# A change to a kernel

A Trainium2 kernel in raw Bass. Each change is traced through the code before it is run; then its result is given, and at the end why.

## The inputs

From the reference program:

~~~python
D_MODEL = 2048
BATCH = 1
SEQ = 512
DEPTH = 1
CHUNK = 64
EPS = 1e-6
POOL_WINDOWS = (2, 4, 8, 16)
POOL_GROUPS = len(POOL_WINDOWS)
POOL_WIDTH = D_MODEL // 4
POOL_GC = POOL_WIDTH // POOL_GROUPS
CONV_WIDTH = D_MODEL // 4
CONV_K = 3
ATTN_HEADS = 8
HEAD_DIM = D_MODEL // 16
ATTN_WIDTH = ATTN_HEADS * HEAD_DIM
IDX_HEADS = 8
IDX_DIM = 64
TOPK_MAX = 256
QBLOCK = 128
N_BRANCH = 3
D_FF = 4 * D_MODEL
COL_SIZES = (
    POOL_WIDTH,
    CONV_WIDTH,
    CONV_WIDTH,
    CONV_WIDTH,
    ATTN_WIDTH,
    ATTN_WIDTH,
    ATTN_WIDTH,
    IDX_HEADS * IDX_DIM,
    IDX_DIM,
    IDX_HEADS,
    N_BRANCH * D_MODEL,
)
IN_WIDTH = sum(COL_SIZES)
kernel_name = "hybrid_pool_conv_dsa_block"
_drawn_inputs = setup_inputs
def setup_inputs(seed: int = 0) -> dict:
    key = jax.random.key(seed)
    ks = jax.random.split(key, 16)
    f32 = jnp.float32
    def nrm(k, shape, fan_in):
        return jax.random.normal(k, shape, f32) * (fan_in ** -0.5)
    return {
        "x": jax.random.normal(ks[0], (BATCH, SEQ, D_MODEL), f32),
        "norm1": 1.0 + 0.02 * jax.random.normal(ks[1], (DEPTH, D_MODEL), f32),
        "w_in": nrm(ks[2], (DEPTH, D_MODEL, IN_WIDTH), D_MODEL),
        "pool_w": nrm(ks[3], (DEPTH, POOL_GROUPS, POOL_GC, POOL_GC), POOL_GC),
        "pool_scale": 1.0 + 0.02 * jax.random.normal(ks[4], (DEPTH, POOL_WIDTH), f32),
        "conv_w": nrm(ks[5], (DEPTH, CONV_K, CONV_WIDTH), CONV_K),
        "q_gain": 1.0 + 0.02 * jax.random.normal(ks[6], (DEPTH, HEAD_DIM), f32),
        "k_gain": 1.0 + 0.02 * jax.random.normal(ks[7], (DEPTH, HEAD_DIM), f32),
        "w_pool_out": nrm(ks[8], (DEPTH, POOL_WIDTH, D_MODEL), POOL_WIDTH),
        "w_conv_out": nrm(ks[9], (DEPTH, CONV_WIDTH, D_MODEL), CONV_WIDTH),
        "w_attn_out": nrm(ks[10], (DEPTH, ATTN_WIDTH, D_MODEL), ATTN_WIDTH),
        "w_o": nrm(ks[11], (DEPTH, D_MODEL, D_MODEL), D_MODEL),
        "norm2": 1.0 + 0.02 * jax.random.normal(ks[12], (DEPTH, D_MODEL), f32),
        "w_ff1": nrm(ks[13], (DEPTH, D_MODEL, D_FF), D_MODEL),
        "w_ff2": nrm(ks[14], (DEPTH, D_FF, D_MODEL), D_FF),
    }
def setup_inputs(seed=0):
    import zlib
    import numpy as np
    out = dict(_drawn_inputs(seed))
    spreads = {}
    factors = {'pool_scale': 7.006, 'q_gain': 8.0, 'k_gain': 8.0, 'norm2': 3.559}
    for name, (base, spread) in spreads.items():
        noise = np.random.default_rng([zlib.crc32(name.encode()), seed]).standard_normal(out[name].shape)
        drawn = base * np.exp(spread * noise) if base else spread * noise
        out[name] = __import__('jax').numpy.asarray(drawn.astype(out[name].dtype))
    for name, factor in factors.items():
        out[name] = (out[name] * factor).astype(out[name].dtype)
    return out
~~~

## The kernel

This version passes the check below. Parts that the changes do not touch are left out, as marked.

~~~python
from contextlib import ExitStack
import concourse.bass as bass
from concourse import mybir
F32 = mybir.dt.float32
F32R = mybir.dt.float32r
ALU = mybir.AluOpType
ACT = mybir.ActivationFunctionType
P = 128
COLS = 256
UK = 2
SLOTS = 4
RAWS = 4
PREFETCH = 3
XG_AHEAD = 4
SQ_AT = 3
# ... lines 16 to 22 stand in the diff
POOL_WINDOWS = (2, 4, 8, 16)
# ... lines 24 to 27 left out
IDX_DIM = 64
# ... lines 29 to 33 left out
def build(nc, xT, x, cst_dram, w_in, pool_w, w_po, w_co, w_ao, w_o, w_f1, w_f2, out):
    D, S = xT.shape
    FF = w_f1.shape[1]
    KT = D // P
    TT = S // P
    TOPK = min(TOPK_MAX, S // 4)
    HD = D // 16
# ... lines 41 to 49 left out
    KIW = IDX_DIM + IDX_HEADS
# ... lines 51 to 56 left out
    u_b, u_w = u_g, u_g + 4 * KT
    F1_PAIRS = FF // (2 * COLS)
    assert FF == 4 * D and F1_PAIRS == 16
    ctx = ExitStack()
    with ctx:
        base = -(-nc.sbuf_base // 32) * 32
        def at(name, shape, dt, offset):
            return nc.alloc_sbuf_tensor_at(name, shape, dt, offset=base + offset)
        KB = 1024
        act_hi = at("act_hi", [P, KT, S], F32R, 0)
        act_lo = at("act_lo", [P, KT, S], F32R, 32 * KB)
        BR = 64 * KB
# ... lines 69 to 105 left out
        sf = [[at(f"sf{h}_{n}", [P, 2, 4, 2 * P], F32R, 8 * o * KB) for n, o in enumerate(pages)]
              for h, pages in enumerate(((3, 8, 10, 20, 6, 7, 2), (0, 21, 22, 14, 1, 12, 15)))]
        f_wh = [at(f"f_wh{i}", [P, 4 * COLS], F32R, o * 512) for i, o in enumerate((64, 80, 368, 395))]
        f_wl = [at(f"f_wl{i}", [P, 4 * COLS], F32R, o * 512) for i, o in enumerate((72, 88, 376, 403))]
# ... lines 110 to 115 stand in the diff
        piece_lo = [at(f"piece_lo{i}", [P, S], F32R, (146 + 4 * i) * KB) for i in range(4)]
# ... lines 117 to 121 left out
        h_dram = nc.dram_tensor("h_dram", (KT, P, S), F32, kind="Internal").ap()
        br_dram = nc.dram_tensor("br_dram", (KT, 2, P, S), F32, kind="Internal").ap()
# ... lines 124 to 129 stand in the diff
        w_lo = at("w_lo", [P, SLOTS, UK, COLS], F32R, R + 8 * KB)
        w_raw = at("w_raw", [P, RAWS, 2 * UK, COLS], F32, R + 16 * KB)
        T = 192 * KB
# ... lines 133 to 139 stand in the diff
        sq_lo = at("sq_lo", [P, 2, S], F32R, T)
# ... lines 141 to 172 left out
        main = ctx.enter_context(nc.psum_tensor("main", [P, 4, S], F32))
        aux = ctx.enter_context(nc.psum_tensor("aux", [P, 4, S], F32))
        def sem(name):
            return ctx.enter_context(nc.semaphore(name))
        raw_landed = [sem(f"raw_landed{i}") for i in range(RAWS)]
        hi_ready, lo_ready, unit_done = sem("hi_ready"), sem("lo_ready"), sem("unit_done")
# ... lines 179 to 187 left out
        st_cleared = sem("st_cleared")
# ... lines 189 to 210 left out
        x2_spilled = [sem(f"x2_spilled{i}") for i in range(3)]
        turned, a_ready, h2_mixed, h2_hi, h2_lo = (
# ... lines 213 to 219 stand in the diff
        f_spilled = [sem(f"f_spilled{i}") for i in range(PIECES)]
        block_landed = [sem(f"block_landed{i}") for i in range(6)]
        sum_copied, sum_paired, sum_stored = sem("sum_copied"), sem("sum_paired"), sem("sum_stored")
# ... lines 223 to 225 left out
        y_added, out_written = sem("y_added"), sem("out_written")
        dve_chain = sem("dve_chain")
        topk_done = sem("topk_done")
# ... lines 229 to 234 stand in the diff
        FIRST_G = [(n, g) for g in range(4) for n in (0, 5)] + [(1, g) for g in range(4)] + THEN
        FIRST_W = [(n, g) for gs in ((0, 1), (2, 3)) for n in ((0, 1, 5)) for g in gs] + THEN
        LAST = NORMAL[:20] + [(n, g) for n in (5, 6) for g in range(4)]
        SUMS = ([(0, g) for g in range(4)] + [(i, g) for g in range(4) for i in (2, 1)] + [(3, g) for g in range(4)])
# ... lines 239 to 246 left out
        K2 = 28 * 8 + 14 * F1_PAIRS
# ... lines 248 to 253 left out
            return J, G - G_BASE[J]
# ... lines 255 to 261 stand in the diff
        def block_of(J, n, g):
            k = order_of(J).index((n, g)) + (28 if J == 7 else 0)
# ... lines 264 to 281 left out
        def hi_at(J, k):
            return (g_wh if J < 6 else f_wh)[slot(k)]
        def lo_at(J, k):
# ... lines 285 to 290 stand in the diff
                    (0, 1), (6, 1), (1, 1), (4, 1), (5, 1), (2, 1), (3, 1))
# ... lines 292 to 295 left out
        X2_TURNS = ([(0, j, 1) for j in range(4)] + [(0, j, 0) for j in range(4)] + [(1, j, 1) for j in range(4)] +
# ... lines 297 to 305 stand in the diff
            return GS_MIXES.index((n, h)) + 1
# ... lines 307 to 310 left out
        def h2_at(n, h):
            return H2_SPLITS.index((n, h)) + 1
        def h2_mix_at(n, h):
            return H2_MIXES.index((n, h)) + 1
# ... lines 315 to 381 left out
        def unit(pe, g, j, kt0, last_kt, bank, hi, lo, width=COLS, banks=main):
# ... lines 383 to 415 left out
        def _(sp):
# ... lines 417 to 485 left out
            def load_group(G):
                J, r = phase_of(G)
                of = J if r >= 3 else J - 1
                if r < 3 and J == 1:
                    sp.wait_ge(f_lo, 24 + 2 * r)
                elif r >= 3 or J != 8:
                    product, total = LAST_READERS[r - 3]
                    sp.wait_ge(f_lo, k_of(of, *product) + 1)
                    sp.wait_ge(t_done, t_of(of, *total))
                if J < 6:
                    w, k1, n1 = w_in, 0, c_gate + (J % 3) * D + (J // 3) * S
                else:
                    w, k1, n1 = w_f2, (J - 8) // 2 * D, J % 2 * S
                for b, (block, g) in enumerate(GROUPS[r]):
                    r0 = k1 + (D // 2 if block in (21, 22) else 0) + 2 * g * P
                    c0 = n1 + (D // 2 if block in (12, 22) else 0)
                    sp.dma_start(group_at(J, G)[:, b], w[r0:r0 + 2 * P, c0:c0 + S].rearrange(
                        "(k p) c -> p k c", p=P)).then_inc(group_landed[G % 3], 16)
# ... lines 504 to 628 left out
            def spill_x2(it, v):
                for u in range(2):
                    c0 = v * (D // 2) + it * S
# ... lines 632 to 640 stand in the diff
            sp.wait_ge(sum_stored, sums_at(13))
            load_f1(0, 0, 0, 0)
            sp.wait_ge(f_lo, 28 * 7 + 24)
            load_t(0, f1x, 0, f1_landed[1])
            sp.wait_ge(y_added, 16)
# ... lines 646 to 659 left out
            def spill_f(o):
                q, idx = o // 7, o % 7
                sp.wait_ge(s_lo, o + 1)
                for hl, piece in ((0, piece_hi[o % PIECES]), (1, piece_lo[o % PIECES])):
                    sp.dma_start(f_dram[q // 4, S_SLOT[idx], hl, :, (q % 4) * S:(q % 4 + 1) * S],
                                 piece[:].bitcast(F32)).then_inc(f_spilled[o % PIECES], 16)
# ... lines 666 to 674 left out
            sp.wait_ge(f_lo, k_at(0, 1, 0) + 1)
            load_t(3, f1x, 0, f1_landed[2])
            for n, h in FIRST_PAIR[2:12]:
                sp.wait_ge(f_lo, k_at(0, n, h) + 1)
                if (n, h) == (0, 1):
# ... lines 680 to 726 stand in the diff
            load_group(G0 + 3)
# ... lines 728 to 762 left out
        def _(pe):
            H = (0, KT - 1)
            def score_product(n):
# ... lines 766 to 771 left out
# ... lines 772 to 780 stand in the diff
# ... lines 781 to 916 left out
            def granule(J, n, g):
# ... lines 918 to 947 left out
                if g == 0 and J == 6:
# ... lines 949 to 952 left out
                    if n == 3:
                        pe.wait_ge(y_added, 1)
                    if n == 2:
                        pe.wait_ge(y_added, 2)
# ... lines 957 to 969 stand in the diff
                        pe.wait_ge(y_added, y0 + 1)
                    if n == 2:
                        pe.wait_ge(y_added, y0 + 2)
# ... lines 973 to 979 stand in the diff
# ... lines 980 to 1037 left out
            for idx, (n, g) in enumerate(order_of(7)):
# ... lines 1039 to 1047 left out
                if idx == 23:
# ... lines 1049 to 1108 stand in the diff
                for n, g in order_of(J):
                    granule(J, n, g)
        @block.scalar
        def _(act):
            act.wait_ge(st_cleared, 1)
# ... lines 1114 to 1441 left out
            for idx, (n, g) in enumerate(order_of(7)):
# ... lines 1443 to 1460 left out
                if idx == 27:
# ... lines 1462 to 1469 stand in the diff
                if n == 3:
                    act.wait_ge(f1_landed[3][h], 16 * (q + 1))
# ... lines 1472 to 1513 stand in the diff
            def hi_s(q, idx):
                o = 7 * q + idx
                if o >= PIECES:
                    act.wait_ge(f_spilled[o % PIECES], 32 * (o // PIECES))
                if idx < 3:
                    act.wait_ge(f_squared, 4 * q + 3)
                else:
                    act.wait_ge(s_mixed, 4 * q + {3: 1, 4: 2, 5: 3, 6: 4}[idx])
# ... lines 1522 to 1540 stand in the diff
            hi1(0, 2, 0)
# ... lines 1542 to 1554 left out
            hi1(0, 1, 1)
            square_x2(1, 2)
# ... lines 1557 to 1565 stand in the diff
            def load_s(c, n, freed):
                for s in range(PIECES):
                    act.wait_ge(f_spilled[s], 32 * ((28 * (c + 1) - s + PIECES - 1) // PIECES))
                act.wait_ge(g_done, freed)
                for h in range(2):
                    act.dma_start(sf[h][n].rearrange("p l k c -> p l (k c)").bitcast(F32),
                                  f_dram[c, n, :, :, h * 2 * S:(h + 1) * 2 * S].rearrange("l p c -> p l c")
# ... lines 1573 to 1591 stand in the diff
                        load_s(c + 1, (4, 3, 2)[idx - 23], K2 + 28 * it + 20)
# ... lines 1593 to 1597 left out
        def _(dve):
            chain = Chain(dve, dve_chain)
            def scale_of_tokens():
# ... lines 1601 to 1606 left out
# ... lines 1607 to 1613 stand in the diff
                                         act_hi[:, kt, :].bitcast(F32), ALU.mult, ALU.subtract).then_inc(xg_lo, 1)
# ... lines 1615 to 1820 left out
            def lo2(J, n, g):
                k = k_of(J, n, g)
                dve.wait_ge(f_hi, k + 1)
                dve.tensor_tensor(lo_at(J, k)[:], source_of(J, n, g).rearrange("p k c -> p (k c)"),
                                  hi_at(J, k)[:].bitcast(F32), ALU.subtract).then_inc(f_lo, 1)
            def mix_t1(J, g):
                b11, b12 = landed(J, place_of(J, 0, g)), landed(J, first_12(J, g))
                if J == 1:
# ... lines 1829 to 1835 stand in the diff
            def mix_t3(J, g):
                b22, b12, dest = landed(J, place_of(J, 3, g)), landed(J, place_of(J, 4, g)), landed(J, place_of(J, 4, g))
                dve.tensor_tensor(dest, b22, b12, ALU.add).then_inc(t_done, 1)
# ... lines 1839 to 2177 left out
            for idx, (n, g) in enumerate(order_of(7)):
# ... lines 2179 to 2207 left out
                    lo_h2(5, 0)
# ... lines 2209 to 2234 stand in the diff
            def lo1(q, n, h):
                k = k_at(q, n, h)
                dve.wait_ge(f_hi, k + 1)
                dve.tensor_tensor(lo_at(8, k)[:], f1_source(q, n, h).rearrange("p k c -> p (k c)"),
                                  hi_at(8, k)[:].bitcast(F32), ALU.subtract).then_inc(f_lo, 1)
            def norm2():
# ... lines 2241 to 2252 left out
                chain.wait()
# ... lines 2254 to 2273 stand in the diff
                    dve.wait_ge(s_lo, 7 * q + 1)
                    ins = dve.tensor_tensor(cf[:, 1, :], cf[:, 3, :], cf[:, 1, :], ALU.subtract)
                elif i == 1:
                    dve.wait_ge(s_mixed, 4 * q + 1)
                    ins = dve.tensor_tensor(cf[:, 3, :], cf[:, 2, :], cf[:, 3, :], ALU.subtract)
                elif i == 2:
                    dve.wait_ge(s_lo, 7 * q + 4)
                    ins = dve.tensor_tensor(cf[:, 1, :], cf[:, 1, :], cf[:, 2, :], ALU.subtract)
                else:
                    dve.wait_ge(s_mixed, 4 * q + 3)
                    dve.wait_ge(s_lo, 7 * q + 2)
                    ins = dve.tensor_tensor(cf[:, 0, :], cf[:, 0, :], cf[:, 1, :], ALU.add)
                ins.then_inc(s_mixed, 1)
            def s_source(idx):
                return cf[:, (1, 0, 2, 1, 3, 1, 0)[idx], :]
            def lo_s(q, idx):
                o = 7 * q + idx
                dve.wait_ge(s_hi, o + 1)
# ... lines 2292 to 2315 stand in the diff
            add_w(7, 8)
# ... lines 2317 to 2343 left out
            dve.wait_ge(kept, 3)
            chain.step(dve.tensor_tensor(keeps[:, 1, :], keeps[:, 1, :], keeps[:, 2, :], ALU.subtract))
            dve.wait_ge(g_done, k_at(0, 3, 1) + 1)
            chain.wait()
# ... lines 2348 to 2360 stand in the diff
                bank = (aux, aux, main, aux, aux, aux, aux, main, main)[i]
                b0 = (2, 0, 2, 0, 0, 0, 2, 0, 2)[i]
                y = yb[it % 2][block]
                dve.wait_ge(g_done, K2 + 28 * it + (8 if i < 2 else 20 if i < 7 else 24 if it == 7 and i == 7 else 28))
# ... lines 2365 to 2452 left out
        def _(pool):
# ... lines 2454 to 2463 left out
            for n in range(14 + 3):
# ... lines 2465 to 2476 left out
                if 1 <= n < 15:
                    for kind, b in ((2, 3), (0, 1)):
                        pool.dma_start(sum_rows_of(n - 1, kind), block_rows(n - 1, b),
                                       accum_op=ALU.add).then_inc(sum_paired, 16)
                if 2 <= n < 16:
                    pool.dma_start(sum_rows_of(n - 2, 1), sum_rows_of(n - 2, 2),
                                   max_dma_last_dim=8 * S, accum_op=ALU.add).then_inc(sum_stored, 16)
# ... lines 2484 to 2489 stand in the diff
        return np.ascontiguousarray(a).reshape(-1, P).T
# ... lines 2491 to 2513 left out
~~~

## The check

Each version is built for the chip and then run in the instruction-level simulator with its race detector on. The run must end, and the outputs must be finite and agree with the reference within bounds. A version can fail by a data race, a semaphore race, a deadlock, NaN or inf, wrong values, a read of memory that it has not written, or a refusal by the build. The simulator fills memory that was never written with NaN and refuses most reads of bytes that still belong to an earlier tile.

## Change 1, to the kernel above

~~~diff
--- before.py
+++ after.py
@@ -16,7 +16,6 @@
 SQUARES_AT = 10
 SUMS_AT = 15
 SPREAD_AT = 18
-BEFORE_X = 13
 EPS = 1e-6
 MASKED = -1e36
 EMPTY = -3.0e38
@@ -110,6 +109,7 @@
         f1raw = [at(f"f1raw{i}", [P, 2, 4, COLS], F32, o * 512) for i, o in enumerate((176, 208, 427, 144))]
         f1x = at("f1x", [P, 2, 4, COLS], F32, 411 * 512)
         keeps = at("keeps", [P, 3, S], F32, 128 * KB)
+        kept_wide = [at(f"kept_wide{i}", [P, 2, S], F32, (128 + 4 * i) * KB) for i in range(2)]
         cf_low = at("cf_low", [P, 4, S], F32, 136 * KB)
         cf = cf_low[:, :, :]
         piece_hi = [at(f"piece_hi{i}", [P, S], F32R, (144 + 4 * i) * KB) for i in range(4)]
@@ -124,6 +124,7 @@
         s_dram = nc.dram_tensor("s_dram", (3, TT, P, D), F32, kind="Internal").ap()
         t_dram = nc.dram_tensor("t_dram", (4, 4, 4, P, 2 * S), F32, kind="Internal").ap()
         x2_dram = nc.dram_tensor("x2_dram", (TT, P, D), F32, kind="Internal").ap()
+        f1t_dram = nc.dram_tensor("f1t_dram", (F1_PAIRS, 2, 2, P, 4 * COLS), F32, kind="Internal").ap()
         f_dram = nc.dram_tensor("f_dram", (4, 7, 2, P, 4 * S), F32, kind="Internal").ap()
         R = 160 * KB
         w_hi = at("w_hi", [P, SLOTS, UK, COLS], F32R, R)
@@ -133,7 +134,6 @@
         cst = at("cst", [P, C_N], F32, T)
         poolw = at("poolw", [P, NW, P], F32, T + 1504)
         st = at("st", [P, 512], F32, T + 3552)
-        cleared = at("cleared", [P, S], F32R, BR + 60 * KB)
         T = T + 5600
         sq = at("sq", [P, 2, S], F32, T)
         sq_hi = at("sq_hi", [P, 2, S], F32R, T + 4096)
@@ -213,7 +213,7 @@
             sem("turned"), sem("a_ready"), sem("h2_mixed"), sem("h2_hi"), sem("h2_lo"))
         f1_landed = [[sem(f"f1_landed{i}_{h}") for h in range(2)] for i in range(4)]
         t_done, f_hi, f_lo, g_done = sem("t_done"), sem("f_hi"), sem("f_lo"), sem("g_done")
-        kept, c_added, f_relued, f_squared = sem("kept"), sem("c_added"), sem("f_relued"), sem("f_squared")
+        kept, c_read, c_added, f_relued, f_squared = sem("kept"), sem("c_read"), sem("c_added"), sem("f_relued"), sem("f_squared")
         s_mixed, s_hi, s_lo = sem("s_mixed"), sem("s_hi"), sem("s_lo")
         f21_added = sem("f21_added")
         PIECES = 4
@@ -229,6 +229,7 @@
         LATE_F = 6
         S_SLOT = (6, 5, 0, 1, 4, 2, 3)
         CH_ORDER = (0, 2, 1, 3)
+        HI_S_AT, LO_S_AT, MIX_S_AT = (5, 6, 7, 8, 9, 11, 13), (6, 7, 8, 9, 10, 12, 13), (6, 7, 10, 11)
         NORMAL = ([(n, g) for g in range(4) for n in (0, 1)] + [(n, g) for g in range(4) for n in (4, 3, 2)] +
                   [(n, g) for g in range(4) for n in (5, 6)])
         THEN = ([(4, g) for g in range(4)] + [(n, g) for g in range(4) for n in (3, 2)] + [(6, g) for g in range(4)])
@@ -255,7 +256,7 @@
         def k_of(J, n, g):
             return (28 * J if J < 8 else K2 + 28 * (J - 8)) + order_of(J).index((n, g))
         def t_of(J, i, g):
-            return (16 * (J - 1) if J < 8 else 200 + 16 * (J - 8)) + SUMS.index((i, g)) + 1
+            return (16 * (J - 1) if J < 8 else 140 + 16 * (J - 8)) + SUMS.index((i, g)) + 1
         def place_of(J, n, g):
             r, b = {0: (g, 0), 3: (4 + g, 0), 4: (4 + g, 1), 5: (8 + g // 2, g % 2)}[n]
             return G_BASE[J] + r, b
@@ -285,6 +286,7 @@
             return (g_wl if J < 6 else f_wl)[slot(k)]
         FIRST_PAIR = ((0, 0), (1, 0), (3, 0), (2, 0), (4, 0), (0, 1), (5, 0), (5, 1), (4, 1), (1, 1),
                       (2, 1), (3, 1), (6, 0), (6, 1))
+        PAIR_ORDER = (0, 5, 2, 1, 4, 3, 6)
         GS_SPLITS = ((1, 0), (1, 1), (4, 0), (4, 1), (2, 0), (3, 0), (2, 1), (3, 1))
         GS_MIXES = GS_SPLITS
         M_SPLITS = ((0, 0), (6, 0), (1, 0), (4, 0), (2, 0), (5, 0), (3, 0),
@@ -297,9 +299,20 @@
                     [(1, j, 0) for j in range(4)])
         X2_SQUARES = ((0, 3), (0, 0), (0, 1), (0, 2), (1, 1), (1, 3), (1, 0), (1, 2))
         def k_at(q, n, h):
-            return 28 * 8 + 14 * q + (2 * n + h if q else FIRST_PAIR.index((n, h)))
-        def t_at(q, i, h):
-            return 80 + 8 * (q - 1) + 2 * i + h + 1
+            return 28 * 8 + 14 * q + (2 * PAIR_ORDER.index(n) + h if q else FIRST_PAIR.index((n, h)))
+        def t_at(q, n, h):
+            return 80 + 4 * (q - 1) + {2: 0, 6: 2}[n] + h + 1
+        def f1_block(q, kk, nn, h):
+            r0, c0 = (8 * kk + 4 * h) * P, (q // 4) * D + nn * (D // 2) + (q % 4) * COLS
+            return w_f1[r0:r0 + 4 * P, c0:c0 + COLS].rearrange("(k p) c -> p k c", p=P)
+        def f1_table(q, i, h):
+            return f1t_dram[q, i, h].rearrange("p (k c) -> p k c", k=4)
+        def table_at(q, h):
+            return 32 * 14 + 32 * (2 * (q - 1) + h + 1)
+        def chain_banks(q):
+            return main[:, 2 * (q % 2):2 * (q % 2) + 2, :]
+        def kept_at(q, i):
+            return 4 * q + i if q else i + 1
         def gs_at(n, h):
             return GS_SPLITS.index((n, h)) + 1
         def gs_mix_at(n, h):
@@ -632,9 +645,10 @@
                     sp.dma_start(x2_dram[2 * u:2 * u + 2, :, c0:c0 + S].rearrange("t p c -> p t c"),
                                  yw[it][2 * u + v]).then_inc(x2_spilled[1 + v], 16)
             def load_f1(q, kk, nn, h):
-                r0, c0 = (8 * kk + 4 * h) * P, (q // 4) * D + nn * (D // 2) + (q % 4) * COLS
-                sp.dma_start(f1raw[2 * kk + nn][:, h], w_f1[r0:r0 + 4 * P, c0:c0 + COLS].rearrange(
-                    "(k p) c -> p k c", p=P)).then_inc(f1_landed[2 * kk + nn][h], 16)
+                sp.dma_start(f1raw[2 * kk + nn][:, h], f1_block(q, kk, nn, h)).then_inc(f1_landed[2 * kk + nn][h], 16)
+            def load_table(q, i, h):
+                sp.wait_ge(sum_paired, table_at(q, h))
+                sp.dma_start(f1raw[i][:, h], f1_table(q, i, h)).then_inc(f1_landed[i][h], 16)
             sp.wait_ge(g_done, k_of(7, 2, 3) + 1)
             def load_t(i, dest, h, landed):
                 sp.dma_start(dest[:, h], t_dram[3, i, h].rearrange("p (k c) -> p k c", k=4)).then_inc(landed[h], 16)
@@ -680,47 +694,53 @@
                     load_t(1, f1raw[0], 1, f1_landed[0])
                 elif n == 1:
                     load_t(3, f1x, 1, f1_landed[2])
-                else:
-                    load_f1(1, *{2: (0, 0), 3: (1, 1), 4: (0, 1), 5: (1, 0)}[n], h)
+                elif n == 4:
+                    load_table(1, 1, h)
+                else:
+                    load_f1(1, *{2: (0, 0), 3: (1, 1), 5: (1, 0)}[n], h)
             for q in range(1, F1_PAIRS - 1):
                 spills = [7 * (q - 1) + idx for idx in range(7)]
                 def spill_next():
                     if spills:
                         spill_f(spills.pop(0))
                 for h in range(2):
-                    sp.wait_ge(t_done, t_at(q, 0, h))
                     sp.wait_ge(f_lo, k_at(q, 0, h) + 1)
+                    load_table(q, 0, h)
+                spill_next()
+                for h in range(2):
+                    sp.wait_ge(t_done, t_at(q, 2, h))
+                    sp.wait_ge(f_lo, k_at(q, 1, h) + 1)
                     load_f1(q + 1, 0, 0, h)
                 spill_next()
+                for h in range(2):
+                    sp.wait_ge(f_lo, k_at(q, 4, h) + 1)
+                    load_table(q + 1, 1, h)
+                    spill_next()
+                for h in range(2):
+                    sp.wait_ge(t_done, t_at(q, 6, h))
+                    load_f1(q + 1, 1, 0, h)
                 spill_next()
                 for h in range(2):
                     sp.wait_ge(f_lo, k_at(q, 3, h) + 1)
-                    sp.wait_ge(t_done, t_at(q, 2, h))
                     load_f1(q + 1, 1, 1, h)
-                    if h:
-                        spill_next()
-                for h in range(2):
-                    sp.wait_ge(f_lo, k_at(q, 4, h) + 1)
-                    load_f1(q + 1, 0, 1, h)
-                    spill_next()
-                for h in range(2):
-                    sp.wait_ge(f_lo, k_at(q, 5, h) + 1)
-                    sp.wait_ge(t_done, t_at(q, 3, h))
-                    load_f1(q + 1, 1, 0, h)
-                    spill_next()
+                spill_next()
+                spill_next()
             q = F1_PAIRS - 1
             G0 = G_BASE[8]
-            sp.wait_ge(t_done, t_at(q, 0, 1))
-            sp.wait_ge(f_lo, k_at(q, 0, 1) + 1)
+            for h in range(2):
+                sp.wait_ge(f_lo, k_at(q, 0, h) + 1)
+                load_table(q, 0, h)
+            spill_f(7 * (q - 1))
+            sp.wait_ge(t_done, t_at(q, 2, 1))
+            sp.wait_ge(f_lo, k_at(q, 1, 1) + 1)
             load_group(G0)
-            for idx in range(2):
-                spill_f(7 * (q - 1) + idx)
+            spill_f(7 * (q - 1) + 1)
+            sp.wait_ge(f_lo, k_at(q, 4, 1) + 1)
+            load_group(G0 + 2)
+            spill_f(7 * (q - 1) + 2)
+            spill_f(7 * (q - 1) + 3)
             sp.wait_ge(f_lo, k_at(q, 3, 1) + 1)
             load_group(G0 + 1)
-            spill_f(7 * (q - 1) + 2)
-            spill_f(7 * (q - 1) + 3)
-            sp.wait_ge(f_lo, k_at(q, 4, 1) + 1)
-            load_group(G0 + 2)
             spill_f(7 * (q - 1) + 4)
             spill_f(7 * (q - 1) + 5)
             spill_f(7 * (q - 1) + 6)
@@ -772,9 +792,6 @@
                 lo_p = IDX_DIM * (h % 2)
                 pe.matmul(aux[:, n % 2, 0:P * (i + 1)], qiT[lo_p:lo_p + IDX_DIM, h // 2, i * P:(i + 1) * P],
                           kiT[lo_p:lo_p + IDX_DIM, 0:P * (i + 1)], start=True, stop=True).then_inc(score_mm, 1)
-            pe.wait_ge(st_cleared, 2)
-            for n in range(BEFORE_X):
-                pe.matmul(main[:, 3, :], cleared[:, 0:P], cleared[:], start=True, stop=True)
             for g in range(5 * UP):
                 p = g // 2 % 2 if g < 2 * UP else g // UP
                 j = g // 4 * 2 + g % 2 if g < 2 * UP else g % UP
@@ -957,13 +974,19 @@
                     if n == 6:
                         pe.wait_ge(y_added, 4)
                 if g == 0 and J > 6:
-                    if n == 0 and J != 8:
-                        pe.wait_ge(y_added, y0 - (3 if J > 8 else 2))
-                    if n == 1 and J != 8:
-                        pe.wait_ge(y_added, y0 - (2 if J > 8 else 1))
+                    if n == 0:
+                        if J == 8:
+                            pe.wait_ge(c_read, 3 * (F1_PAIRS - 1))
+                        else:
+                            pe.wait_ge(y_added, y0 - (3 if J > 8 else 2))
+                    if n == 1:
+                        if J == 8:
+                            pe.wait_ge(c_read, 3 * (F1_PAIRS - 1))
+                        else:
+                            pe.wait_ge(y_added, y0 - (2 if J > 8 else 1))
                     if n == 4:
                         if J == 8:
-                            pe.wait_ge(c_added, 3 * F1_PAIRS)
+                            pe.wait_ge(f21_added, F1_PAIRS)
                         else:
                             pe.wait_ge(y_added, y0)
                     if n == 3:
@@ -973,7 +996,7 @@
                     if n == 5 and J == 7:
                         pe.wait_ge(a_ready, 8)
                     if n == 5 and J == 8:
-                        pe.wait_ge(f_squared, 4 * F1_PAIRS)
+                        pe.wait_ge(f21_added, F1_PAIRS)
                     if n == 6:
                         pe.wait_ge(y_added, y0 + 3)
                 if g in (0, 2):
@@ -1049,60 +1072,77 @@
                     pe.wait_ge(y_added, 16)
                     for j in range(4):
                         turn_x2(1, j, 1, aux[:, j, :])
-            def f1_granule(q, n, h):
-                k = k_at(q, n, h)
-                if q:
-                    bank = main[:, (q % 2, 2, q % 2, 2, q % 2, 3, q % 2)[n], :]
-                else:
-                    bank = (aux[:, 0, :], aux[:, 1, :], aux[:, 2, :], aux[:, 3, :], main[:, 0, :], main[:, 3, :],
-                            main[:, 0, :])[n]
+            def f1_first(n, h):
+                k = k_at(0, n, h)
+                bank = (aux[:, 0, :], aux[:, 1, :], aux[:, 2, :], aux[:, 3, :], main[:, 0, :], main[:, 3, :],
+                        main[:, 0, :])[n]
                 if h == 0:
-                    if q == 0 and n < 4:
+                    if n < 4:
                         pe.wait_ge(a_ready, 12)
                         pe.wait_ge(y_added, 16)
-                    if q == 0 and n == 4:
+                    if n == 4:
                         pe.wait_ge(a_ready, 13)
-                    if q == 0 and n == 5:
+                    if n == 5:
                         pe.wait_ge(a_ready, 16)
-                    if q == 0 and n == 6:
+                    if n == 6:
                         pe.wait_ge(c_added, 2)
-                    if n == 0 and q >= 2:
-                        pe.wait_ge(f_squared, 4 * (q - 2) + 4)
-                    if n == 1 and q:
-                        pe.wait_ge(c_added, 3 * q - 1)
-                    if n == 2 and q:
-                        pe.wait_ge(kept, 3 * q + 1)
-                    if n == 3 and q:
-                        pe.wait_ge(kept, 3 * q + 2)
-                    if n == 4 and q:
-                        pe.wait_ge(kept, 3 * q + 3)
-                    if n == 5 and q:
-                        pe.wait_ge(c_added, 3 * q)
-                    if n == 6 and q:
-                        pe.wait_ge(c_added, 3 * q + 1)
-                if q == 0:
-                    pe.wait_ge(h2_lo, h2_at(n, h))
+                pe.wait_ge(h2_lo, h2_at(n, h))
                 pe.wait_ge(f_lo, k + 1)
-                fresh = n in (0, 1, 5) if q else n < 6
                 for j in range(4):
                     sh, sl = sf[h][n][:, 0, j, :], sf[h][n][:, 1, j, :]
                     for m in range(2):
                         part = bank[:, m * 2 * P:(m + 1) * 2 * P]
                         cols = slice(j * COLS + m * P, j * COLS + (m + 1) * P)
-                        first = fresh and h == 0 and j == 0 and m == 0
+                        first = n < 6 and h == 0 and j == 0 and m == 0
                         last = h == 1 and j == 3
                         pe.matmul(part, hi_at(8, k)[:, cols], sh, start=first, stop=False, skip_group_check=True)
                         pe.matmul(part, hi_at(8, k)[:, cols], sl, start=False, stop=False, skip_group_check=True)
                         mm = pe.matmul(part, lo_at(8, k)[:, cols], sh, start=False, stop=last, skip_group_check=True)
                 mm.then_inc(g_done, 1)
+            def f1_granule(q, n, h):
+                k = k_at(q, n, h)
+                banks = aux[:, 0:2, :] if n in (1, 3) else aux[:, 2:4, :] if n == 5 else chain_banks(q)
+                if h == 0:
+                    if n == 0:
+                        if q == 1:
+                            pe.wait_ge(c_added, 3)
+                        else:
+                            pe.wait_ge(f21_added, q - 1)
+                    if n == 5:
+                        if q == 1:
+                            pe.wait_ge(kept, 3)
+                        else:
+                            pe.wait_ge(c_read, 3 * (q - 2) + 1)
+                    if n == 2:
+                        pe.wait_ge(kept, kept_at(q, 0))
+                    if n == 1 and q > 1:
+                        pe.wait_ge(c_read, 3 * (q - 2) + 3)
+                    if n == 4:
+                        pe.wait_ge(kept, kept_at(q, 1))
+                    if n == 3:
+                        pe.wait_ge(kept, kept_at(q, 2))
+                    if n == 6:
+                        pe.wait_ge(c_read, 3 * (q - 1) + 2)
+                pe.wait_ge(f_lo, k + 1)
+                for j in range(4):
+                    both, sh = sf[h][n][:, :, j, :], sf[h][n][:, 0, j, :]
+                    for m in range(2):
+                        cols = slice(j * COLS + m * P, j * COLS + (m + 1) * P)
+                        first = n in (0, 1, 5) and h == 0 and j == 0
+                        last = h == 1 and j == 3
+                        pe.matmul(banks[:, m, :].rearrange("p (a c) -> p a c", a=2), hi_at(8, k)[:, cols], both,
+                                  start=first, stop=False, skip_group_check=True)
+                        mm = pe.matmul(banks[:, m, 0:2 * P], lo_at(8, k)[:, cols], sh, start=False, stop=last,
+                                       skip_group_check=True)
+                mm.then_inc(g_done, 1)
             for n, h in FIRST_PAIR:
-                f1_granule(0, n, h)
+                f1_first(n, h)
                 if (n, h) == (1, 0):
                     pe.wait_ge(y_added, 18)
                     for j in range(4):
                         turn_x2(1, j, 0, main[:, j, :])
             for q in range(1, F1_PAIRS):
-                for n in range(7):
+                for n in PAIR_ORDER:
                     f1_granule(q, n, 0)
                     f1_granule(q, n, 1)
             for J in range(8, 16):
@@ -1462,8 +1502,8 @@
                     for j in range(4):
                         turned_x2(1, j, 1, aux[:, j, :])
             def f1_source(q, n, h):
-                return (f1raw[0][:, h], f1x[:, h], f1x[:, h] if q else f1raw[0][:, h], f1raw[3][:, h], f1raw[1][:, h],
-                        f1raw[2][:, h], f1x[:, h])[n]
+                return (f1raw[0][:, h], (f1raw[0] if q else f1x)[:, h], (f1x if q else f1raw[0])[:, h], f1raw[3][:, h],
+                        f1raw[1][:, h], f1raw[2][:, h], f1x[:, h])[n]
             def hi1(q, n, h):
                 k = k_at(q, n, h)
                 act.wait_ge(g_done, k - 3)
@@ -1472,42 +1512,41 @@
                 elif q == 0:
                     j, count = {0: (0, 1), 1: (1, 2), 2: (0, 2), 4: (1, 2), 5: (2, 2 - h), 6: (2, 2 + h)}[n]
                     act.wait_ge(f1_landed[j][h], 16 * count)
-                elif n == 0:
-                    act.wait_ge(f1_landed[0][h], 16 * (q + 2))
-                elif n == 5:
-                    act.wait_ge(f1_landed[2][h], 16 * (q + 2))
-                else:
-                    act.wait_ge(t_done, t_at(q, {1: 0, 2: 1, 4: 2, 6: 3}[n], h))
+                elif n in (0, 1):
+                    act.wait_ge(f1_landed[0][h], 16 * (2 * q + 1 + n))
+                elif n in (4, 5):
+                    act.wait_ge(f1_landed[n - 3][h], 16 * (q + 2))
+                else:
+                    act.wait_ge(t_done, t_at(q, n, h))
                 act.activation(hi_at(8, k)[:], f1_source(q, n, h).rearrange("p k c -> p (k c)"),
                                ACT.Copy).then_inc(f_hi, 1)
+            def keep_first(i):
+                act.wait_ge(g_done, k_at(0, i, 1) + 1)
+                if i == 0:
+                    act.wait_ge(x2_spilled[1], 32)
+                    act.wait_ge(h2_lo, h2_at(0, 1))
+                    act.wait_ge(h2_mixed, h2_mix_at(2, 1))
+                act.activation(keeps[:, i, :], aux[:, i, :], ACT.Copy).then_inc(kept, 1)
             def keep(q, i):
-                if q:
-                    act.wait_ge(g_done, k_at(q, i, 1) + 1)
-                    act.wait_ge(c_added, 3 * (q - 1) + (3, 2, 2)[i])
-                    if q == 1 and i == 2:
-                        act.wait_ge(f21_added, 1)
-                    bank = main[:, (q % 2, 2, q % 2)[i], :]
-                else:
-                    act.wait_ge(g_done, k_at(0, i, 1) + 1)
-                    if i == 0:
-                        act.wait_ge(x2_spilled[1], 32)
-                        act.wait_ge(h2_lo, h2_at(0, 1))
-                        act.wait_ge(h2_mixed, h2_mix_at(2, 1))
-                    bank = aux[:, i, :]
-                act.activation(keeps[:, i, :], bank, ACT.Copy).then_inc(kept, 1)
+                act.wait_ge(g_done, k_at(q, (0, 2, 1)[i], 1) + 1)
+                act.wait_ge(c_added, (3 * (q - 1) + (2 if q > 1 else 3), 3 * q, 3 * q + 1)[i])
+                if i == 1 and q == 1:
+                    act.wait_ge(f21_added, 1)
+                act.activation(kept_wide[i % 2][:], (chain_banks(q), chain_banks(q), aux[:, 0:2, :])[i],
+                               ACT.Copy).then_inc(kept, 1)
+            def keep_low(q):
+                act.wait_ge(g_done, k_at(q, 6, 1) + 1)
+                act.wait_ge(s_lo, 7 * (q - 1) + 5)
+                act.wait_ge(s_mixed, 4 * (q - 1) + 4)
+                act.activation(cf[:, 3, :].rearrange("p (m c) -> p m c", m=2), chain_banks(q)[:, :, 2 * P:4 * P],
+                               ACT.Copy).then_inc(kept, 1)
             def square_f(q, i):
-                if i < 3:
-                    act.wait_ge(c_added, 3 * q + (2, 2, 3)[i])
-                    source = cf[:, i, :]
-                elif q:
-                    act.wait_ge(g_done, k_at(q, 6, 1) + 1)
-                    act.wait_ge(s_lo, 7 * (q - 1) + 5)
-                    source = main[:, q % 2, :]
-                else:
-                    act.wait_ge(f21_added, 1)
-                    source = cf[:, i, :]
-                act.activation(cf[:, i, :], source, ACT.Relu).then_inc(f_relued, 1)
-                act.wait_ge(f_relued, 4 * q + i + 1)
+                if i == 3:
+                    act.wait_ge(f21_added, q + 1)
+                else:
+                    act.wait_ge(c_added, 3 * q + ((3, 2, 1) if q else (2, 2, 3))[i])
+                act.activation(cf[:, i, :], cf[:, i, :], ACT.Relu).then_inc(f_relued, 1)
+                act.wait_ge(f_relued, 4 * q + ((2, 1, 0, 3) if q else (0, 1, 2, 3))[i] + 1)
                 act.activation(cf[:, i, :], cf[:, i, :], ACT.Square).then_inc(f_squared, 1)
             def s_source(idx):
                 return cf[:, (1, 0, 2, 1, 3, 1, 0)[idx], :]
@@ -1522,19 +1561,23 @@
                 act.activation(piece_hi[o % PIECES][:], s_source(idx), ACT.Copy).then_inc(s_hi, 1)
             def act_after(q, k):
                 late = LATE_F if q == F1_PAIRS else 0
-                if q:
-                    if k == 1:
-                        square_f(q - 1, 1)
-                    if k == 3:
-                        square_f(q - 1, 2)
-                        square_f(q - 1, 3)
-                    hi_at_k = (4, 5, 6, 7, 8, 10, 13 if q == F1_PAIRS - 1 else 11)
-                    if k - late in hi_at_k:
-                        hi_s(q - 1, hi_at_k.index(k - late))
-                if 0 < q < F1_PAIRS and k in (5, 7, 9):
-                    keep(q, (k - 5) // 2)
+                if q == 1 and k == 1:
+                    square_f(0, 1)
+                    square_f(0, 2)
+                if q > 1 and k == 1:
+                    square_f(q - 1, 1)
+                if q > 1 and k == 3:
+                    square_f(q - 1, 0)
+                if q > 1 and k == 2:
+                    keep_low(q - 1)
+                if k == 4:
+                    square_f(q - 1, 3)
+                if k - late in HI_S_AT:
+                    hi_s(q - 1, HI_S_AT.index(k - late))
+                if q < F1_PAIRS and k in (5, 9, 12):
+                    keep(q, (5, 9, 12).index(k))
                 if q < F1_PAIRS and k == 13:
-                    square_f(q, 0)
+                    square_f(q, 2)
             hi1(0, 0, 0)
             hi1(0, 1, 0)
             hi1(0, 3, 0)
@@ -1557,9 +1600,9 @@
             hi_h2(2, 1)
             hi1(0, 2, 1)
             hi_h2(3, 1)
-            keep(0, 0)
+            keep_first(0)
             hi1(0, 3, 1)
-            keep(0, 1)
+            keep_first(1)
             hi1(0, 6, 0)
             hi1(0, 6, 1)
             square_f(0, 0)
@@ -1573,19 +1616,19 @@
                                   ).then_inc(s_landed[n], 16)
             for q in range(1, F1_PAIRS):
                 for k in range(14):
-                    hi1(q, k // 2, k % 2)
+                    hi1(q, PAIR_ORDER[k // 2], k % 2)
                     act_after(q, k)
-                    if q == F1_PAIRS - 1 and k in (5, 7, 13):
-                        n = {5: 0, 7: 1, 13: 3}[k]
+                    if q == F1_PAIRS - 1 and k in (5, 7, 11):
+                        n = {5: 0, 7: 5, 11: 1}[k]
                         load_s(0, n, k_at(q, n, 1) + 1)
             for J in range(8, 16):
                 it, c = J - 8, (J - 8) // 2
                 for idx, (n, g) in enumerate(order_of(J)):
                     hi2(J, n, g)
-                    if it == 0 and idx in (1, 3):
-                        load_s(0, 4 if idx == 1 else 2, K2)
-                    if it == 0 and idx in (11, 12):
-                        load_s(0, idx - 6, K2)
+                    if it == 0 and idx in (0, 1, 3):
+                        load_s(0, (4, 3, None, 2)[idx], K2)
+                    if it == 0 and idx == 11:
+                        load_s(0, 6, K2)
                     if it % 2 and it < 7 and idx in (11, 12):
                         load_s(c + 1, idx - 11, K2 + 28 * it + 8)
                     if it % 2 and it < 7 and idx in (23, 24, 25):
@@ -1607,7 +1650,6 @@
                 chain.wait()
                 chain.step(dve.tensor_tensor(r4sq, r4, r4, ALU.mult))
             dve.memset(st[:, 510:512], 0.0).then_inc(st_cleared, 1)
-            dve.memset(cleared[:].bitcast(F32), 0.0).then_inc(st_cleared, 1)
             def xg_tile(kt):
                 dve.wait_ge(xg_hi, kt + 1)
                 dve.scalar_tensor_tensor(act_lo[:, kt, :], xin[:, kt, :], cst[:, C_G1 + kt:C_G1 + kt + 1],
@@ -1829,7 +1871,7 @@
                     dve.wait_ge(c_spilled, 256)
                 elif J == 8:
                     dve.wait_ge(f_lo, K2)
-                    dve.wait_ge(t_done, 200)
+                    dve.wait_ge(t_done, 140)
                 else:
                     dve.wait_ge(f_lo, k_of(J - 1, 6, g) + 1)
                 dve.tensor_tensor(tx_at(J)[g][:], b12, b11, ALU.add).then_inc(t_done, 1)
@@ -2209,26 +2251,18 @@
                 if idx == 25:
                     lo_h2(3, 0)
             def f1_source(q, n, h):
-                return (f1raw[0][:, h], f1x[:, h], f1x[:, h] if q else f1raw[0][:, h], f1raw[3][:, h], f1raw[1][:, h],
-                        f1raw[2][:, h], f1x[:, h])[n]
-            def mix1(q, i, h):
-                b11, b12, b21, b22, x1 = [f1raw[j][:, h] for j in range(4)] + [f1x[:, h]]
-                if i == 0:
+                return (f1raw[0][:, h], (f1raw[0] if q else f1x)[:, h], (f1x if q else f1raw[0])[:, h], f1raw[3][:, h],
+                        f1raw[1][:, h], f1raw[2][:, h], f1x[:, h])[n]
+            def mix1(q, n, h):
+                t1, b21, b22, x1 = [f1raw[j][:, h] for j in (0, 2, 3)] + [f1x[:, h]]
+                if n == 2:
                     dve.wait_ge(f_lo, k_at(q - 1, 6, h) + 1)
-                    dve.wait_ge(f1_landed[0][h], 16 * (q + 2))
-                    dve.wait_ge(f1_landed[1][h], 16 * (q + 2))
-                    ins = dve.tensor_tensor(x1, b12, b11, ALU.add)
-                elif i == 1:
-                    dve.wait_ge(f_lo, k_at(q, 1, h) + 1)
-                    dve.wait_ge(t_done, t_at(q, 0, h))
+                    dve.wait_ge(f1_landed[0][h], 16 * (2 * q + 2))
                     dve.wait_ge(f1_landed[3][h], 16 * (q + 1))
-                    ins = dve.tensor_tensor(x1, b22, x1, ALU.add)
-                elif i == 2:
-                    dve.wait_ge(t_done, t_at(q, 0, h))
-                    ins = dve.tensor_tensor(b12, b22, b12, ALU.add)
+                    ins = dve.tensor_tensor(x1, b22, t1, ALU.add)
                 else:
                     dve.wait_ge(f_lo, k_at(q, 2, h) + 1)
-                    dve.wait_ge(t_done, t_at(q, 1, h))
+                    dve.wait_ge(t_done, t_at(q, 2, h))
                     dve.wait_ge(f1_landed[2][h], 16 * (q + 2))
                     ins = dve.tensor_tensor(x1, b21, x1, ALU.add)
                 ins.then_inc(t_done, 1)
@@ -2254,20 +2288,30 @@
                 chain.step(dve.tensor_tensor(r2sq, r2sq, nt2, ALU.mult))
                 chain.wait()
                 chain.step(dve.tensor_scalar(r2sq_neg, r2sq, -1.0, None, ALU.mult))
+            def fold(out, wide):
+                halves = wide.rearrange("p m (a c) -> p m a c", a=2)
+                return dve.tensor_tensor(out.rearrange("p (m c) -> p m c", m=2), halves[:, :, 0], halves[:, :, 1], ALU.add)
+            def read_c11(q):
+                dve.wait_ge(g_done, k_at(q, 5, 1) + 1)
+                dve.wait_ge(kept, kept_at(q, 0))
+                dve.tensor_tensor(kept_wide[0][:], aux[:, 2:4, :], kept_wide[0][:], ALU.add).then_inc(c_read, 1)
+            def read_c22(q):
+                dve.wait_ge(g_done, k_at(q, 4, 1) + 1)
+                dve.wait_ge(kept, kept_at(q, 2))
+                dve.tensor_tensor(kept_wide[0][:], kept_wide[0][:], chain_banks(q), ALU.subtract).then_inc(c_read, 1)
+            def read_c12(q):
+                dve.wait_ge(g_done, k_at(q, 3, 1) + 1)
+                dve.wait_ge(kept, kept_at(q, 1))
+                dve.tensor_tensor(kept_wide[1][:], aux[:, 0:2, :], kept_wide[1][:], ALU.subtract).then_inc(c_read, 1)
             def add_c(q, i):
-                dve.wait_ge(g_done, k_at(q, (3, 4, 5)[i], 1) + 1)
-                dve.wait_ge(kept, 3 * q + 3)
-                if q:
-                    dve.wait_ge(s_lo, 7 * (q - 1) + (6 if i == 1 else 7))
-                    dve.wait_ge(s_mixed, 4 * q)
-                bank, kept_part = main[:, (2, q % 2, 3)[i], :], keeps[:, (2, 1, 0)[i], :]
-                if i == 0:
-                    ins = dve.tensor_tensor(cf[:, i, :], bank, kept_part, ALU.subtract)
-                elif i == 1:
-                    ins = dve.tensor_tensor(cf[:, i, :], kept_part, bank, ALU.subtract)
-                else:
-                    ins = dve.tensor_tensor(cf[:, i, :], bank, kept_part, ALU.add)
-                ins.then_inc(c_added, 1)
+                dve.wait_ge(c_read, 3 * (q - 1) + (3, 2, 1)[i])
+                dve.wait_ge(s_lo, 7 * (q - 1) + (7, 6, 3)[i])
+                dve.wait_ge(s_mixed, 4 * (q - 1) + (4, 4, 3)[i])
+                fold(cf[:, i, :], kept_wide[i == 0]).then_inc(c_added, 1)
+            def add_c21(q):
+                dve.wait_ge(kept, kept_at(q, 3))
+                low = cf[:, 3, :].rearrange("p (m c) -> p m c", m=2)
+                dve.tensor_tensor(low, chain_banks(q)[:, :, 0:2 * P], low, ALU.add).then_inc(f21_added, 1)
             def mix_s(q, i):
                 if i == 0:
                     dve.wait_ge(f_squared, 4 * q + 4)
@@ -2292,24 +2336,31 @@
                 dve.tensor_tensor(piece_lo[o % PIECES][:], s_source(idx), piece_hi[o % PIECES][:].bitcast(F32),
                                   ALU.subtract).then_inc(s_lo, 1)
             def dve_after(q, k):
-                if k == 1:
-                    add_c(q - 1, 2)
-                if k == 1 and q == 1:
+                late = LATE_F if q == F1_PAIRS else 0
+                if q == 1 and k == 1:
                     dve.wait_ge(g_done, k_at(0, 6, 1) + 1)
                     dve.tensor_tensor(cf[:, 3, :], main[:, 0, :], keeps[:, 2, :], ALU.add).then_inc(f21_added, 1)
-                if k == 2 and q == 1:
+                if q == 1 and k == 2:
                     norm2()
-                late = LATE_F if q == F1_PAIRS else 0
-                if k - late in (6, 7, 9, 10):
-                    mix_s(q - 1, (6, 7, 9, 10).index(k - late))
-                lo_at_k = (5, 6, 7, 8, 9, 11, 13 if q == F1_PAIRS - 1 else 12)
-                if k - late in lo_at_k:
-                    lo_s(q - 1, lo_at_k.index(k - late))
+                if q > 1 and k == 1:
+                    read_c12(q - 1)
+                if q > 1 and k == 2:
+                    add_c(q - 1, 0)
+                if q > 1 and k == 3:
+                    add_c21(q - 1)
+                if k - late in MIX_S_AT:
+                    mix_s(q - 1, MIX_S_AT.index(k - late))
+                if k - late in LO_S_AT:
+                    lo_s(q - 1, LO_S_AT.index(k - late))
                 if q < F1_PAIRS:
+                    if k == 8:
+                        read_c11(q)
+                    if k == 11:
+                        add_c(q, 2)
                     if k == 12:
+                        read_c22(q)
+                    if k == 13:
                         add_c(q, 1)
-                    if k == 13:
-                        add_c(q, 0)
             lo1(0, 0, 0)
             lo1(0, 1, 0)
             add_w(7, 7)
@@ -2348,13 +2399,16 @@
             dve.tensor_tensor(cf[:, 0, :], aux[:, 3, :], keeps[:, 1, :], ALU.add).then_inc(c_added, 1)
             dve.tensor_tensor(cf[:, 1, :], keeps[:, 1, :], main[:, 0, :], ALU.subtract).then_inc(c_added, 1)
             lo1(0, 6, 1)
+            dve.wait_ge(g_done, k_at(0, 5, 1) + 1)
+            dve.wait_ge(kept, 3)
+            dve.tensor_tensor(cf[:, 2, :], main[:, 3, :], keeps[:, 0, :], ALU.add).then_inc(c_added, 1)
             for q in range(1, F1_PAIRS):
                 for k in range(14):
-                    n, h = k // 2, k % 2
-                    lo1(q, n, h)
-                    if h and n in (0, 1, 2, 4):
-                        mix1(q, n if n < 3 else 3, 0)
-                        mix1(q, n if n < 3 else 3, 1)
+                    lo1(q, PAIR_ORDER[k // 2], k % 2)
+                    if k in (3, 4):
+                        mix1(q, 2, k - 3)
+                    if k in (5, 9):
+                        mix1(q, 6, k // 9)
                     dve_after(q, k)
             def add_y(it, i):
                 block = (3, 0, 3, 1, 2, 3, 1, 0, 2)[i]
@@ -2484,6 +2538,28 @@
                 if n >= 3:
                     pool.dma_start(sum_rows_of(n - 3, 3), sum_rows_of(n - 3, 1),
                                    max_dma_last_dim=8 * S, accum_op=ALU.add).then_inc(sum_stored, 16)
+            def table_unit(i):
+                return 1 + i // 2, i % 2
+            units = 2 * (F1_PAIRS - 1)
+            for i in range(units + 1):
+                pool.wait_ge(sum_copied, 64 * 14 + 32 * i)
+                pool.wait_ge(sum_paired, 32 * 14 + 32 * max(i - 1, 0))
+                if i < 14:
+                    pool.wait_ge(f_lo, 12 * i + 4)
+                elif i < 18:
+                    pool.wait_ge(lo_ready, u_b + 16 * (i - 14) + 1)
+                elif i < 22:
+                    pool.wait_ge(f_lo, 28 * 6 + 14 * (i - 18) + 4)
+                elif i < units:
+                    pool.wait_ge(f_lo, k_at(i - 21, 0, 0) + 1)
+                if i < units:
+                    q, h = table_unit(i)
+                    for t in range(2):
+                        pool.dma_start(f1_table(q, t, h), f1_block(q, 0, t, h)).then_inc(sum_copied, 16)
+                if i:
+                    q, h = table_unit(i - 1)
+                    for t in range(2):
+                        pool.dma_start(f1_table(q, t, h), f1_block(q, t, 1, h), accum_op=ALU.add).then_inc(sum_paired, 16)
 def constants(norm1, norm2, pool_scale, conv_w, q_gain, k_gain):
     import numpy as np
     def by_tile(a):
~~~

### Trace

1. The hunks in order.
- `BEFORE_X`, `cleared`, its memset and the warm-up matmuls on `main[:, 3]` go, with `st_cleared` value 2.
- `kept_wide` is added: two 4 KiB buffers at 128 and 132 KB, over `keeps`.
- `f1t_dram` is added, with `f1_block`, `f1_table`, `table_at`.
- Semaphore `c_read` is added.
- `HI_S_AT`, `LO_S_AT`, `MIX_S_AT` are new positions in the 14-step pair loop.
- The `t_of` base goes from 200 to 140. `PAIR_ORDER`, `k_at`, `t_at`, `kept_at`, `chain_banks` are new or changed.
- SP loads tables into `f1raw[0]` and `f1raw[1]`, with new waits and spill places.
- PE splits `f1_first` from `f1_granule`, which now uses two banks at a time; J = 8 waits change.
- ACT changes `f1_source`, `hi1`, the keeps, `square_f`, `act_after`, `load_s` places.
- DVE changes `mix1`, adds `fold`, `read_c*`, `add_c21`, and rewrites `add_c` and `dve_after`.
- Pool builds 30 table units on `sum_copied` and `sum_paired`.

2. Warm-up removal. The removed `pe.wait_ge(st_cleared, 2)` goes with its memset. ACT's `act.wait_ge(st_cleared, 1)` still meets `memset(st[:, 510:512])`. Closed.

3. Table contents. Table 0 copies `f1_block(q, 0, 0, h)` and adds block (0, 1), giving b11+b12; table 1 copies (0, 1) and adds (1, 1), giving b12+b22. These equal the old `mix1` sums 0 and 2.

4. Can an accumulate pass its copy, or a load pass its accumulate? At trip i Pool waits `sum_copied` >= 896+32i, which is all copies through unit i-1, then accumulates unit i-1. It also waits `sum_paired` >= 448+32(i-1), so units up to i-2 are complete. SP waits `table_at(1, 0)` = 480 and, for the last, `table_at(15, 1)` = 448+960 = 1408, which unit 29 completes at i = 30. The Trainium skill says DMAs are ordered only by the full completion count, and each value here is a full count. Closed.

5. Landing counts. `f1_landed[0][h]` is 32 after pair 0, 48 after `load_f1(1, 0, 0, h)`, 64 after the table. `hi1` waits 16*(2q+1+n): 48 for n = 0 and 64 for n = 1. For q = 2 they are 80 and 96. `f1_landed[1]` and `[2]` reach 16(q+2). Closed.

6. `t_done` counts. DVE issues `mix1(q,2,0)`, `(q,2,1)`, `(q,6,0)`, `(q,6,1)` at k = 3, 4, 5, 9. `t_at` gives 81, 82, 83, 84 for q = 1; q = 15 ends at 140, the new base. Closed.

7. Reuse of `f1raw`. The table overwrites `f1raw[0]` after `f_lo` of n = 0. The next b11 waits for `t_at(q, 2, h)` and `f_lo` of n = 1, which are the two readers of the table. `f1raw[2]` waits for `t_at(q, 6, h)`, whose mix waited for `f_lo` of n = 2, later than n = 5. Closed.

8. PSUM. For q = 1 the chain is `main[:, 2:4]`, for q = 2 `main[:, 0:2]`. At q = 3 PE waits `f21_added` >= 2, met by `add_c21(1)`, the last reader of those banks. `aux[:, 2:4]` waits for `read_c11(q-1)` = 3(q-2)+1 and `aux[:, 0:2]` for `read_c12(q-1)` = 3(q-2)+3. Each m has its own bank, so one `start` at j = 0 per bank clears only its own group. Each product fills 512 fp32 columns, one bank. Closed.

9. `kept_wide`. `keep(1, 0)` waits `c_added` 3 and `keep(1, 1)` also `f21_added` 1, which free `keeps`. `keep(q, 2)` overwrites buffer 0 after `c_added` 3q+1, the fold by `add_c(q, 2)`. The third `kept` increment of pair 0 is in lines left out. The order of `c_read` is c11, c22, c12, matching `(3, 2, 1)[i]`. Closed on the printed lines.

10. Squares. For q > 0 the order is `square_f(q, 2)`, then 1, 0, 3 in the next pair; `(2, 1, 0, 3)[i]` gives relu counts 1, 2, 3, 4. The three squares that `hi_s` needs for idx < 3 are the first three. Closed.

11. The positions of the S splits are next. Does each `mix_s` follow the `lo_s` it waits for? The old code had mixes at (6, 7, 9, 10) and `lo_at_k` = (5, 6, 7, 8, 9, 11, ...), so `lo_s` idx 0 stood at k = 5, one step before mix 0. Now `LO_S_AT` = (6, 7, 8, 9, 10, 12, 13) and `MIX_S_AT` = (6, 7, 10, 11). Both first entries are 6.

12. Inside `dve_after` the order is:
`if k - late in MIX_S_AT: mix_s(...)`, then `if k - late in LO_S_AT: lo_s(...)`.
At q = 1, k = 6, late = 0, the first call is `mix_s(0, 0)`. It waits `f_squared` >= 4, then `dve.wait_ge(s_lo, 7 * q + 1)` with q = 0, so `s_lo` >= 1.

13. Who raises `s_lo` to 1? The increment is in `lo_s`: `ALU.subtract).then_inc(s_lo, 1)`, on DVE. The first one is `lo_s(0, 0)`, issued by `dve_after(1, 6)` after `mix_s(0, 0)`. No earlier k of q = 1 is in `LO_S_AT`. Could an unseen earlier call supply it? The passing code made the o = 0 split from `dve_after(1, 5)`, and SP spills o on `s_lo` >= o+1, so an extra earlier increment would already have broken those counts. No changed line adds one.

14. Does another engine get DVE past it? ACT issues `hi_s(0, 0)` at k = 5 and raises `s_hi` to 1, but that only satisfies the wait inside `lo_s(0, 0)`, behind the blocked wait. A wait on DVE's own queue for an increment later in that queue never ends. ACT then stops at an `f_hi`/`g_done` dependency, since `lo1(1, 1, 1)` at k = 7 never runs and PE waits for its `f_lo`. SP stops in `spill_f(0)` on `s_lo` >= 1.

15. Other mixes, briefly. Mix 1 at k = 7 waits only for `s_mixed` 1. Mix 2 at k = 10 waits `s_lo` 4, met by idx 3 at k = 9. Mix 3 at k = 11 waits `s_lo` 2. Only mix 0 is inverted, and it would be so in every pair, also at q = 16 with late = 6 (both at k = 12).

16. Weighing. The table, bank and buffer protocols close on their counts. The self-wait in step 12 is met on every schedule, at the seventh step of pair 1, before any output is written. No race or wrong value was found ahead of it. The forecast is a deadlock of DVE on `s_lo` >= 1, with the other engines waiting behind it.

Verdict before the run: it deadlocks (chance of passing: 4 in 100).

### Result

The version deadlocked.

~~~text
DeadlockException: Deadlock detected!
simulate(): machine quiescent with 45 timeline(s) still parked — deadlock:
  core 0 I-1055: parked on SemWait { wait: SyncWait { sync_type: semaphore, id: 225, ant_name: Some("s_lo"), wait_mode: sem_ge_imm, wait_value: Some(1), wait_reg: None }, receive_overhead_ns: 0 }
  core 0 I-17829: parked on SemWait { wait: SyncWait { sync_type: semaphore, id: 223, ant_name: Some("s_mixed"), wait_mode: sem_ge_imm, wait_value: Some(1), wait_reg: None }, receive_overhead_ns: 8 }
  core 0 I-22711: parked on SemWait { wait: SyncWait { sync_type: semaphore, id: 225, ant_name: Some("s_lo"), wait_mode: sem_ge_imm, wait_value: Some(1), wait_reg: None }, receive_overhead_ns: 7 }
  core 0 I-25750: parked on SemWait { wait: SyncWait { sync_type: semaphore, id: 216, ant_name: Some("f_lo"), wait_mode: sem_ge_imm, wait_value: Some(253), wait_reg: None }, receive_overhead_ns: 8 }
[cut]
~~~

## Trying a fix

Step 12 found it: `mix_s(0, 0)` is the wait for `s_lo` 1, ahead of its own `lo_s(0, 0)`. The `s_mixed` 1 wait fits `hi_s(0, 3)` behind it. `MIX_S_AT` missed the one-step shift of `LO_S_AT`; restoring it supplies the order. The message is cut.

~~~diff
--- before.py
+++ after.py
@@ -230,5 +230,5 @@
         S_SLOT = (6, 5, 0, 1, 4, 2, 3)
         CH_ORDER = (0, 2, 1, 3)
-        HI_S_AT, LO_S_AT, MIX_S_AT = (5, 6, 7, 8, 9, 11, 13), (6, 7, 8, 9, 10, 12, 13), (6, 7, 10, 11)
+        HI_S_AT, LO_S_AT, MIX_S_AT = (5, 6, 7, 8, 9, 11, 13), (6, 7, 8, 9, 10, 12, 13), (7, 8, 10, 11)
         NORMAL = ([(n, g) for g in range(4) for n in (0, 1)] + [(n, g) for g in range(4) for n in (4, 3, 2)] +
                   [(n, g) for g in range(4) for n in (5, 6)])
~~~

`lo_s` 0 at k = 6 now precedes mix 0 at 7. ACT needs mix 0 for `hi_s` 3 at 8 and mix 1 for `hi_s` 4 at 9, and DVE reaches both without needing those pieces. Mixes 2 and 3 keep their places, as do all counts. In the tail the mixes stand at 13 and 14. The remaining risk is a second fault in the table, bank or buffer protocols, or in left-out lines of the tail, that the early deadlock hid. Chance of passing: 86 in 100.

The patched version passed the check.

The run confirms that mix 0 after its split ends the deadlock, and that the table, bank and buffer protocols hold in the simulator; the patched version was not run on a chip. The patch cures the fault. It keeps what the code before the change had: mix 0 one step before `hi_s` 3, and mix 1 one step before `hi_s` 4. Putting the `LO_S_AT` branch first in `dve_after` is another place to mend. "`MIX_S_AT` missed the one-step shift" holds for its first two entries only: 9 and 10 had become 10 and 11.

## Why change 1 failed

A wait cannot be met by an increment that stands later in its own queue. The rule comes from the code and the message. The Trainium skill page on PSUM calls the VectorE queue strict FIFO, so a chip would hang too (not run). The mix branch stood first in `dve_after` before the change as well; what protected it was that `lo_at_k` began one step ahead of the mixes.

The trace in hindsight. The forecast was right. Steps 11 to 13 decided it.

Step 14 is false in "ACT then stops at an `f_hi`/`g_done` dependency". `hi1` at k = 8 needs `g_done` >= 243, while splits through k = 6 let PE reach 245. ACT therefore reaches `hi_s(0, 3)` and parks there.

Step 8 is false in "Each product fills 512 fp32 columns": the `hi_at` product with `both` does, but the `lo_at` product writes `banks[:, m, 0:2 * P]`, 256 columns. Both stay within one bank.

Step 13 excluded an unseen `s_lo` increment by argument, and the result settles that. Step 9 left the third `kept` increment of pair 0 to lines left out; the patched version shows that the check met no fault there.

To carry over. When work is moved between numbered steps of an in-order engine's schedule, compare the position tables entry by entry: an increment on the same engine that a wait needs must not fall on a later step than the wait, and where the two fall on the same step, check that the branch that increments the semaphore is issued before the branch on that engine that waits for it.
